# A change to a kernel

A Trainium2 kernel in Tile for eight cores. Each change is traced through the code before it is run; then its result is given, and at the end why.

## The inputs

From the reference program:

~~~python
D_MODEL = 2048
BATCH = 1
SEQ = 512
DEPTH = 2
N_EVEN = (DEPTH + 1) // 2
N_ODD = DEPTH // 2
RMS_EPS = 1e-6
DA_HEADS = 8
DA_QK_DIM = 64
DA_V_DIM = 2 * DA_QK_DIM
DA_WIDTH = DA_HEADS * DA_V_DIM
DA_QK_WIDTH = DA_HEADS * 2 * DA_QK_DIM
DA_QBLOCK = 128
GD_HEADS = 8
GD_DK = 128
GD_DV = 128
GD_WIDTH = GD_HEADS * GD_DV
GD_QKV = 2 * GD_HEADS * GD_DK + GD_WIDTH
GD_CONV = 4
GD_CHUNK = 64
EVEN_MIX = DA_WIDTH + GD_WIDTH
EV_A_END = 2 * DA_QK_WIDTH + 2 * DA_WIDTH
EV_SPLITS = (DA_QK_WIDTH, 2 * DA_QK_WIDTH, 2 * DA_QK_WIDTH + DA_WIDTH, EV_A_END, EV_A_END + GD_QKV, EV_A_END + GD_QKV + GD_WIDTH, EV_A_END + GD_QKV + GD_WIDTH + GD_HEADS)
EVEN_IN = EV_A_END + GD_QKV + GD_WIDTH + 2 * GD_HEADS
SW_HEADS = 32
SW_KV_HEADS = 4
SW_GROUP = SW_HEADS // SW_KV_HEADS
SW_HEAD_DIM = 64
SW_WIDTH = SW_HEADS * SW_HEAD_DIM
SW_KV_WIDTH = SW_KV_HEADS * SW_HEAD_DIM
SW_WINDOW = 128
ODD_SPLITS = (SW_WIDTH, SW_WIDTH + SW_KV_WIDTH, SW_WIDTH + 2 * SW_KV_WIDTH)
def setup_float32(seed: int = 0) -> dict:
    key = jax.random.key(0)
    ks = jax.random.split(key, 21)
    f32 = jnp.float32
    d = D_MODEL
    def nrm(k, shape, s):
        return jax.random.normal(k, shape, f32) * s
    dt = jnp.exp(jax.random.uniform(ks[14], (N_EVEN, GD_HEADS), f32, math.log(1e-3), math.log(1e-1)))
    return {
        'x': nrm(ks[0], (BATCH, SEQ, d), 1.0),
        'c': nrm(ks[1], (BATCH, d), 1.0),
        'norm_w': 1.0 + nrm(ks[2], (DEPTH, d), 0.02),
        'ada_w': nrm(ks[3], (DEPTH, d, 3 * d), 0.5 * d ** -0.5),
        'ada_b': nrm(ks[4], (DEPTH, 3 * d), 0.02),
        'ev_w_in': nrm(ks[5], (N_EVEN, d, EVEN_IN), d ** -0.5),
        'ev_w_out': nrm(ks[6], (N_EVEN, EVEN_MIX, d), EVEN_MIX ** -0.5),
        'ev_lam_q1': nrm(ks[7], (N_EVEN, DA_QK_DIM), 0.1),
        'ev_lam_k1': nrm(ks[8], (N_EVEN, DA_QK_DIM), 0.1),
        'ev_lam_q2': nrm(ks[9], (N_EVEN, DA_QK_DIM), 0.1),
        'ev_lam_k2': nrm(ks[10], (N_EVEN, DA_QK_DIM), 0.1),
        'ev_diff_norm': 1.0 + nrm(ks[11], (N_EVEN, DA_V_DIM), 0.02),
        'ev_conv_w': nrm(ks[12], (N_EVEN, GD_CONV, GD_QKV), GD_CONV ** -0.5),
        'ev_A_log': jnp.log(jax.random.uniform(ks[13], (N_EVEN, GD_HEADS), f32, 1.0, 16.0)),
        'ev_dt_bias': dt + jnp.log(-jnp.expm1(-dt)),
        'ev_delta_norm': 1.0 + nrm(ks[15], (N_EVEN, GD_DV), 0.02),
        'od_w_in': nrm(ks[16], (N_ODD, d, ODD_IN), d ** -0.5),
        'od_w_out': nrm(ks[17], (N_ODD, SW_WIDTH, d), SW_WIDTH ** -0.5),
        'od_sinks': nrm(ks[18], (N_ODD, SW_HEADS), 0.5),
        'final_norm_w': 1.0 + nrm(ks[19], (d,), 0.02),
    }
def setup_float32(seed=0):
    import zlib
    import numpy as np
    out = dict(_drawn_inputs(seed))
    spreads = {}
    factors = {'norm_w': 8.0,
     'ada_b': 3.316,
     'ev_lam_q1': 64.0,
     'ev_lam_k1': 64.0,
     'ev_lam_q2': 8.0,
     'ev_lam_k2': 8.0,
     'ev_diff_norm': 8.0,
     'ev_A_log': 3.03,
     'ev_delta_norm': 8.0,
     'od_sinks': 64.0,
     'final_norm_w': 8.382}
    for name, (base, spread) in spreads.items():
        noise = np.random.default_rng([zlib.crc32(name.encode()), seed]).standard_normal(out[name].shape)
        drawn = base * np.exp(spread * noise) if base else spread * noise
        out[name] = jnp.asarray(drawn.astype(out[name].dtype))
    for name, factor in factors.items():
        out[name] = (out[name] * factor).astype(out[name].dtype)
    return out
def setup_inputs():
    return {k: jnp.asarray(v).astype(jnp.bfloat16) for k, v in setup_float32(0).items()}
~~~

## The kernel

This version passes the check below. Parts that the changes do not touch are left out, as marked.

~~~python
import numpy as np
import ml_dtypes
import concourse.bass as bass
import concourse.tile as tile
from concourse import mybir
BF = mybir.dt.bfloat16
F = mybir.dt.float32
U16 = mybir.dt.uint16
H = mybir.dt.float16
ACT = mybir.ActivationFunctionType
ALU = mybir.AluOpType
AX = mybir.AxisListType.X
GROUPS = [list(range(8))]
EPS = 1e-6
D = 2048
T = 512
KT = 16
NB = 4
def input_shard_spec():
    eight = ("core_a", "core_b", "hbm")
    return {
        "c": (None, eight),
        "ada_w": (None, eight, None),
        "ev_w_out": (None, None, eight),
        "od_w_out": (None, None, eight),
    }
# ... lines 27 to 31 left out
        same = (i[:, None] // (2 * b)) == (i[None, :] // (2 * b))
# ... lines 33 to 73 left out
def kernel(tc: tile.TileContext, ins: dict, outs: list) -> None:
    nc = tc.nc
    out = outs[0]
    V, S, G, PE, SP = nc.vector, nc.scalar, nc.gpsimd, nc.tensor, nc.sync
# ... lines 78 to 86 left out
        def __init__(self, e):
            self.e = e
        def __getattr__(self, name):
            f = getattr(self.e, name)
            if not callable(f):
                return f
            def call(*a, **k):
                r = f(*a, **k)
                if pinned[0] and hasattr(r, "ins"):
                    tc.keep_in_program_order(r)
                return r
            return call
    V, S, G, PE = Eng(V), Eng(S), Eng(G), Eng(PE)
# ... lines 100 to 102 left out
    with contextlib.ExitStack() as es:
# ... lines 104 to 110 left out
        pacc = es.enter_context(tc.psum_pool(name="pacc", bufs=2))
# ... lines 112 to 114 left out
        def ct(shape, dt, name):
            return cst.tile(shape, dt, name=name)
        ph_ = {}
        def wt(shape, dt, name, tag=None):
            return ph_["wk"].tile(shape, dt, name=name, tag=tag or name)
        class _Rot:
            def tile(self, shape, dt, name, tag):
                return ph_["rot"].tile(shape, dt, name=name, tag=tag)
        rot = _Rot()
        def open_phase(name):
            if "es" in ph_:
                ph_["es"].close()
            e = contextlib.ExitStack()
            ph_["wk"] = e.enter_context(tc.tile_pool(name="wk" + name, bufs=1, reuse_waits="tile"))
            ph_["rot"] = e.enter_context(tc.tile_pool(name="rot" + name, bufs=2, reuse_waits="tile"))
            ph_["es"] = e
        def mt(shape, dt, name):
            return mid.tile(shape, dt, name=name)
        def acc(shape=(128, 512), dt=F):
            return pacc.tile(list(shape), dt, name="acc", tag="acc")
        def trp(shape, dt=H):
            return ptr.tile(list(shape), dt, name="trp", tag="trp")
        def dp(shape, dt=F):
            return pd.tile(list(shape), dt, name="dp", tag="dp")
        def lt(shape, dt, name, tag=None):
            return late.tile(shape, dt, name=name, tag=tag or name)
        def gp(shape, dt=F):
            return pg.tile(list(shape), dt, name="gp", tag="gp")
        cT = ct([128, 2], BF, "cT")
        SP.dma_start(out=cT[:], in_=ins["c"][0, :].rearrange("(k p) -> p k", p=128))
        adaw = ins["ada_w"]
        def load_ada(layer, part):
            t = ap_.tile([128, 2, D], BF, name="ada", tag="ada")
            SP.dma_start(out=t[:], in_=adaw[layer, :, part * D:(part + 1) * D].rearrange("(k p) c -> p k c", p=128))
            return t
        pack = ct([128, pack_np.shape[1]], BF, "pack")
        ident = pack[:, 0:128]
        SP.dma_start(out=pack[:, 0:128], in_=pack_d[:, 0:128])
        rows = ct([128, 128], BF, "rows")
        S.dma_start(out=rows[0:32, :], in_=ins["norm_w"][:, :].rearrange("l (k p) -> (l k) p", p=128))
        S.dma_start(out=rows[32:128, :], in_=ins["ada_b"][:, :].rearrange("l (k p) -> (l k) p", p=128))
# ... lines 156 to 159 left out
        S.dma_start(out=fpack[:], in_=fpack_d[:, :])
        xt = []
        for tb in range(NB):
            t = big.tile([128, D], BF, name=f"x{tb}", tag=f"C{tb}")
# ... lines 164 to 168 left out
        def wcol(src, base, width, tilecols, mult=None):
            mult = width if mult is None else mult
            SP.dma_start(
                out=tilecols,
                in_=src[0, :, bass.ds(pid * mult + base, width)].rearrange("(k p) c -> p k c", p=128),
            )
        evw = ins["ev_w_in"]
        odw = ins["od_w_in"]
        w_bq = wp.tile([128, KT, 128], BF, name="w_bq", tag="w4")
        w_bkv = wp.tile([128, 2, KT, 128], BF, name="w_bkv", tag="w8b")
        w_bk, w_bv = w_bkv[:, 0], w_bkv[:, 1]
        w_aqk = wp.tile([128, 2, KT, 128], BF, name="w_aqk", tag="w8")
        w_aq, w_ak = w_aqk[:, 0], w_aqk[:, 1]
        w_nat = wp.tile([128, KT, 384], BF, name="w_nat", tag="w12")
# ... lines 183 to 213 left out
        def late_loads():
            r = [load_ada(0, 2), load_ada(1, 0)]
            w_eo = wp.tile([128, KT, 256], BF, name="w_eo", tag="w_eo")
            SP.dma_start(out=w_eo[:], in_=ins["ev_w_out"][0, :, :].rearrange("(k p) c -> p k c", p=128))
            r += [load_ada(1, 1), load_ada(1, 2)]
            SP.dma_start(out=xown[:], in_=ins["x"][0, :, bass.ds(pid * 256, 256)].rearrange("(t p) c -> p t c", p=128))
            SP.dma_start(out=swc[:], in_=sw_d[bass.ds(pid, 1), :, :, :].rearrange("o a b c -> (o a) b c"))
            SP.dma_start(out=swk[:], in_=swk_d[:, :])
            SP.dma_start(out=sinka[:], in_=sink_d[bass.ds(pid, 1), :, :].rearrange("o p h -> (o p) h"))
            SP.dma_start(out=fw[:], in_=ins["final_norm_w"][bass.ds(pid * 256, 256)].rearrange("(o c) -> o c", o=1).partition_broadcast(128))
            return r, w_eo
        def layer1_loads():
            w_okk = wp.tile([128, KT, 128], BF, name="w_okk", tag="w4")
            w_ov = wp.tile([128, KT, 64], BF, name="w_ov")
            w_oq = wp.tile([128, KT, 256], BF, name="w_oq", tag="w8b")
            w_oz = wp.tile([128, KT, 256], BF, name="w_oz", tag="w8")
            half = pid >> 1
            for i_ in range(2):
                SP.dma_start(out=w_okk[:, :, i_ * 64:(i_ + 1) * 64], in_=odw[0, :, bass.ds(half * 64 + 2048, 64)].rearrange("(k p) c -> p k c", p=128))
            SP.dma_start(out=w_ov[:], in_=odw[0, :, bass.ds(half * 64 + 2304, 64)].rearrange("(k p) c -> p k c", p=128))
            wcol(odw, 0, 256, w_oq[:])
            wcol(odw, 2560, 256, w_oz[:])
            return w_okk, w_ov, w_oq, w_oz
# ... lines 237 to 241 left out
        G.memset(ones_b[:], 1.0)
        def rsqrt(dst, src, scale, shape):
            n = shape[1]
            G.tensor_scalar(dst, src, scale, EPS, op0=ALU.mult, op1=ALU.add)
            G.tensor_tensor(dst, dst, nh[:, 0:n], op=ALU.pow)
# ... lines 247 to 254 left out
        identh = ct([128, 128], H, "identh")
# ... lines 256 to 263 left out
        def gemv(dst_ps, col0, ada):
            for j in range(KT):
                for k in range(2):
                    PE.matmul(dst_ps[:, col0 + j, :], lhsT=ada[:, k, j * 128:(j + 1) * 128], rhs=cond[:, k, :], start=(k == 0), stop=(k == 1))
        def exchange(dst, src, nbytes_pat="R p f -> S p R f"):
            with tc.collective(replica_groups=GROUPS, shared_outs=[dst], sems=1) as cc:
                inc = cc.remote_dma_broadcast_einops(dst, src, remote_sem=cc.sems[0], repeat=nbytes_pat)
                cc.wait_inc(cc.sems[0], inc, acquire=[dst])
# ... lines 272 to 286 left out
        hTt = [big.tile([128, 4, T], H, name=f"hT{i}", tag=f"B{i}") for i in range(4)]
# ... lines 288 to 292 left out
        for tb in range(NB):
            jk = big.tile([128, D], BF, name=f"junk{tb}", tag=f"A{tb}")
# ... lines 295 to 310 left out
        hLt = [big.tile([128, 4, T], H, name=f"hL{i}", tag=f"A{i}") for i in range(4)]
# ... lines 312 to 314 left out
        hf_t = [ap_.tile([128, 4, T], F, name=f"hfa{i}", tag="ada") for i in range(2)]
        hf_t.append(wp.tile([128, 4, T], F, name="hfw", tag="w_eo"))
        hf_all = [hf_t[i // 4][:, i % 4, :] for i in range(12)]
        hf_all += [late.tile([128, T], F, name=f"hfl{i}", tag=t)[:] for i, t in enumerate(("kTa", "qTa", "rhs", "dnz"))]
        def low_part(k):
            dst = hL[k]
            if k % 8 in (2, 5, 7):
                G.tensor_scalar(hf_all[k], hf_all[k], sh0[:, k:k + 1], None, op0=ALU.add)
                G.tensor_tensor(dst, hf_all[k], hT[k], op=ALU.subtract)
            else:
                V.scalar_tensor_tensor(dst, hf_all[k], sh0[:, k:k + 1], hT[k], op0=ALU.add, op1=ALU.subtract)
# ... lines 326 to 339 left out
        def projT(w):
            a = acc()
            for i_, h in enumerate((hT, hL)):
                for k in range(KT):
                    PE.matmul(a[:], lhsT=w[:, k, :], rhs=h[k], start=(i_ == 0 and k == 0), stop=(i_ == 1 and k == KT - 1))
            return a
        cacc = {1: acc(), 0: acc(), 2: gp([128, T])}
        for k in range(KT):
            for s, w in ((1, w_bk), (0, w_bq), (2, w_bv)):
                PE.matmul(cacc[s][:], lhsT=w[:, k, :], rhs=hT[k], start=(k == 0), stop=(k == KT - 1))
        baps = gp([128, NB, 16])
        for k in range(KT):
            for tb in range(NB):
# ... lines 353 to 362 left out
        def conv_branch(s):
            a = cacc[s]
            S.activation(xp[:, s, 3:515], a[:], ACT.Copy)
            cps = gp([128, T])
            for j in range(4):
                PE.matmul(cps[:], lhsT=dg[:, s * 4 + j, :], rhs=xp[:, s, j:j + T], start=(j == 0), stop=(j == 3))
            th = rot.tile([128, T], F, name="cth_", tag="t2")
            S.activation(th[:], cps[:], ACT.Tanh, scale=8.0)
            V.scalar_tensor_tensor(gT[:, s, :], th[:], 1.0, cps[:], op0=ALU.add, op1=ALU.mult)
            if s < 2:
                S.activation(sq[:, s, :], gT[:, s, :], ACT.Square)
        conv_branch(1)
        conv_branch(0)
        conv_branch(2)
        ssps = gp([128, 2, 4])
        for s in range(2):
            for n in range(NB):
# ... lines 380 to 400 left out
        bet = ct([128, 4], F, "bet")
        S.activation(bet[:], ba[:, :, 0], ACT.Tanh, scale=0.5)
        sj = ct([128, 4], F, "sj")
        V.tensor_scalar(bet[:], bet[:], 1.0, 32.0, op0=ALU.add, op1=ALU.mult)
# ... lines 405 to 412 left out
        V.scalar_tensor_tensor(yab[:], ya[:], -1.0, ya[:], op0=ALU.mult, op1=ALU.max)
        S.activation(ey[:, 0:4], yab[:], ACT.Exp, scale=-1.0)
        eal = ct([128, 1], F, "eal")
        S.activation(eal[:], smf[:, 0:1], ACT.Exp)
# ... lines 417 to 421 left out
        V.tensor_scalar(gg[:], gg[:], eal[:, 0:1], -1.0, op0=ALU.mult, op1=ALU.mult)
        gcps = gp([128, 2, 4])
        PE.matmul(gcps[:, 0, :], lhsT=upf, rhs=gg[:], start=True, stop=True)
        PE.matmul(gcps[:, 1, :], lhsT=onesf, rhs=gg[:], start=True, stop=True)
# ... lines 426 to 442 left out
        V.tensor_scalar(ngc[:], gc[:, 0, :], -1.0, None, op0=ALU.mult)
        rowps = gp([128, NB, 128])
        PE.matmul(rowps[:].rearrange("p a b -> p (a b)"), lhsT=onesf, rhs=gup[:].rearrange("p a b -> p (a b)"), start=True, stop=True)
        PE.matmul(rowps[:], lhsT=ident, rhs=imask.unsqueeze(1).to_broadcast([128, NB, 128]), start=False, stop=True, skip_group_check=True)
# ... lines 447 to 450 left out
        for s in range(3):
            tp = trp([128, NB, 128])
            for n in range(NB):
                PE.transpose(tp[:, n, :], gT[:, s, n * 128:(n + 1) * 128], identh[:])
            t = (lt if s == 0 else wt)([128, NB, 128], H, f"nat{s}")
            if s == 0:
                S.activation(t[:], tp[:], ACT.Copy)
            else:
                V.tensor_copy(t[:], tp[:])
            nat.append(t)
        qn, kn, vn = nat
        rhs = lt([128, NB, 2, 128], H, "rhs")
        kd = lt([128, NB, 128], H, "kd")
        for n in range(NB):
            V.tensor_scalar(rhs[:, n, 0, :], vn[:, n, :], irk[:, n:n + 1], None, op0=ALU.mult)
            V.tensor_scalar(rhs[:, n, 1, :], kn[:, n, :], eg[:, n:n + 1], None, op0=ALU.mult)
            V.tensor_scalar(kd[:, n, :], kn[:, n, :], edec[:, n:n + 1], None, op0=ALU.mult)
        kkps = gp([128, NB, 128])
        qkps = gp([128, NB, 128])
        for n in range(NB):
            sl = slice(n * 128, (n + 1) * 128)
# ... lines 472 to 481 left out
        def m1_part(i_):
            m1ps = dp([128, 16, 2])
            gemv(m1ps, 0, ada_late[i_])
            V.tensor_reduce(m1[:, 16 * i_:16 * i_ + 16], m1ps[:], axis=AX, op=ALU.add)
        m1_part(0)
        m1_part(1)
        def rep2(m):
            return m.unsqueeze(1).to_broadcast([128, 2, 128])
        def hn(hf, t):
            return t[:, 2 * hf:2 * hf + 2, :]
        X, Y = [None, None], [None, None]
        for hf in range(2):
            Y[hf] = lrot.tile([128, 2, 128], H, name=f"Y{hf}", tag=f"Y{hf}")
            V.tensor_tensor(Y[hf][:], hn(hf, Nm), rep2(pack[:, 128:256]), op=ALU.mult)
            V.tensor_tensor(Y[hf][:], Y[hf][:], rep2(ident), op=ALU.add)
            tp = trp([128, 2, 128])
            for n in range(2):
                PE.transpose(tp[:, n, :], Y[hf][:, n, :], identh[:])
            X[hf] = lrot.tile([128, 2, 128], H, name=f"X{hf}", tag=f"X{hf}")
            S.activation(X[hf][:], tp[:], ACT.Copy)
        for lv in range(1, 7):
            for hf in range(2):
                q2 = gp([128, 2, 128])
                for n in range(2):
                    PE.matmul(q2[:, n, :], lhsT=Nm[:, 2 * hf + n, :], rhs=X[hf][:, n, :], start=True, stop=True)
                Q = lrot.tile([128, 2, 128], H, name=f"Q{hf}", tag=f"Q{hf}")
                V.tensor_tensor(Q[:], q2[:], rep2(pack[:, 128 * (1 + lv):128 * (2 + lv)]), op=ALU.mult)
                yps = gp([128, 2, 128])
                for n in range(2):
                    PE.matmul(yps[:, n, :], lhsT=Q[:, n, :], rhs=Y[hf][:, n, :], start=True, stop=True)
                if lv < 6:
                    xps = gp([128, 2, 128])
                    PE.matmul(xps[:].rearrange("p a b -> p (a b)"), lhsT=ident, rhs=X[hf][:].rearrange("p a b -> p (a b)"), start=True, stop=True)
                    for n in range(2):
                        PE.matmul(xps[:, n, :], lhsT=Y[hf][:, n, :], rhs=Q[:, n, :], start=False, stop=True, skip_group_check=True)
                    X[hf] = lrot.tile([128, 2, 128], H, name=f"X{hf}", tag=f"X{hf}")
                    S.activation(X[hf][:], xps[:], ACT.Copy)
                Yn = lrot.tile([128, 2, 128], H, name=f"Y{hf}", tag=f"Y{hf}")
                V.tensor_tensor(Yn[:], yps[:], Y[hf][:], op=ALU.add)
# ... lines 521 to 523 left out
        for n in range(NB):
            uw = gp([128, 256])
            PE.matmul(uw[:], lhsT=Y[n // 2][:, n % 2, :], rhs=rhs[:, n, :, :].rearrange("p a b -> p (a b)"), start=True, stop=True)
            V.tensor_scalar(un[:, n, :], uw[:, 0:128], sj[:, n:n + 1], None, op0=ALU.mult)
            S.activation(wn[:, n, :], uw[:, 128:256], ACT.Copy, scale=sjn[:, n:n + 1])
        m1_part(2)
        m1_part(3)
        AT = lt([128, NB, 128], H, "AT")
        GT = lt([128, NB, 128], H, "GT")
        St = [None]
        oF = ap_.tile([128, NB, 2, 128], F, name="oF", tag="ada")
        ss2 = [ct([128, 2], F, f"ss2_{n}") for n in range(NB)]
        def gdn_pre(n):
            if n < NB - 1:
                kda = gp([128, 128])
                PE.matmul(kda[:], lhsT=wn[:, n, :], rhs=kd[:, n, :], start=True, stop=True)
                V.scalar_tensor_tensor(AT[:, n, :], identf, gl[:, n:n + 1], kda[:], op0=ALU.mult, op1=ALU.add)
            gps = gp([128, 128])
            PE.matmul(gps[:], lhsT=qn[:, n, :], rhs=egd[:, n, :], start=True, stop=False)
            PE.matmul(gps[:], lhsT=wn[:, n, :], rhs=qkm[:, n, :], start=False, stop=True)
            S.activation(GT[:, n, :], gps[:], ACT.Copy)
        def gdn_seq(n):
            if n < NB - 1:
                sps = gp([128, 128])
                PE.matmul(sps[:], lhsT=kd[:, n, :], rhs=un[:, n, :], start=True, stop=(n == 0))
                if n > 0:
                    PE.matmul(sps[:], lhsT=AT[:, n, :], rhs=St[n][:], start=False, stop=True)
                st = lt([128, 128], H, f"st{n}")
                V.tensor_copy(st[:], sps[:])
                St.append(st)
            ops = gp([128, 128])
            PE.matmul(ops[:], lhsT=qkm[:, n, :], rhs=un[:, n, :], start=True, stop=(n == 0))
            if n > 0:
                PE.matmul(ops[:], lhsT=GT[:, n, :], rhs=St[n][:], start=False, stop=True)
            S.activation(oF[:, n, 1, :], ops[:], ACT.Copy, scale=rq[:, n:n + 1])
            jk2 = lrot.tile([128, 128], BF, name="jk2", tag="jk2")
            S.activation(jk2[:], ops[:], ACT.Square, scale=rq[:, n:n + 1], accum_out=ss2[n][:, 1:2])
        SK = lt([128, 2, T], H, "SK", "kTa")
        SQ = lt([128, 2, T], H, "SQ", "qTa")
        KL = lt([128, T], H, "KL")
        half = (slice(0, 64), slice(64, 128))
        a = projT(w_ak)
        for m in range(2):
            S.activation(SK[half[m], m, :], a[half[m], :], ACT.Copy)
            V.tensor_tensor(KL[half[m], :], a[half[m], :], SK[half[m], m, :], op=ALU.subtract)
            V.tensor_copy(SK[half[1 - m], m, :], SK[half[m], m, :])
        a = projT(w_aq)
        for m in range(2):
            S.activation(SQ[half[m], m, :], a[half[m], :], ACT.Copy)
            V.tensor_tensor(SQ[half[1 - m], m, :], a[half[m], :], SQ[half[m], m, :], op=ALU.subtract)
        daB = ct([128, T], F, "daB")
        bps = trp([128, T], F)
        PE.matmul(bps[:], lhsT=dac[:, 0:128], rhs=dac[:, 512:1024], start=True, stop=True)
        PE.matmul(bps[:, 384:512], lhsT=ident, rhs=causal, start=False, stop=True, skip_group_check=True)
        S.activation(daB[:], bps[:], ACT.Copy)
        lps_ = {}
        def log_pe(qb):
            nk = (qb + 1) * 128
            qs = slice(qb * 128, nk)
            lps_[qb] = []
            for m in range(2):
                sps = dp([128, T])
                PE.matmul(sps[:, 0:nk], lhsT=SQ[:, m, qs], rhs=SK[:, m, 0:nk], start=True, stop=True)
                PE.matmul(sps[:, 0:nk], lhsT=SQ[half[m], m, qs], rhs=KL[half[m], 0:nk], start=False, stop=True, skip_group_check=True)
                lps_[qb].append(sps)
        def log_sm(qb):
# ... lines 590 to 593 left out
            for m in range(2):
# ... lines 595 to 598 left out
                p = lrot.tile([128, T], H, name=f"p{m}", tag=f"p{m}")
                S.activation(p[:, 0:nk], sps[:, 0:nk], ACT.Exp, bias=mx[:, m:m + 1], scale=-1.0, accum_out=lsum[:, m:m + 1])
                pm.append(p)
            return pm, lsum
        def da_am(qb, pm, lsum):
            nk = (qb + 1) * 128
            rl = ct([128, 2], F, f"rl{qb}")
            V.reciprocal(rl[:], lsum[:])
            cc_ = ct([128, 1], F, f"cc{qb}")
            V.scalar_tensor_tensor(cc_[:], lsum[:, 0:1], nlam[:, 0:1], rl[:, 1:2], op0=ALU.mult, op1=ALU.mult)
            am = lrot.tile([128, T], H, name="am", tag="am")
            V.scalar_tensor_tensor(am[:, 0:nk], pm[1][:, 0:nk], cc_[:, 0:1], pm[0][:, 0:nk], op0=ALU.mult, op1=ALU.add)
            return am, rl
        def da_tr(qb, am):
            tp = trp([128, NB, 128])
            for kb in range(qb + 1):
                PE.transpose(tp[:, kb, :], am[:, kb * 128:(kb + 1) * 128], identh[:])
            aT = lt([128, qb + 1, 128], H, f"aT{qb}")
            S.activation(aT[:, 0:qb + 1, :], tp[:, 0:qb + 1, :], ACT.Copy)
            return aT
        def da_out(qb, aT, rl):
            oy = gp([128, 128])
            ops = oy[:]
            for kb in range(qb + 1):
                PE.matmul(ops, lhsT=aT[:, kb, :], rhs=va[:, kb, :], start=(kb == 0), stop=(kb == qb))
            S.activation(oF[:, qb, 0, :], ops, ACT.Copy, scale=rl[:, 0:1])
            jk2 = lrot.tile([128, 128], BF, name="jk2", tag="jk2")
            S.activation(jk2[:], ops, ACT.Square, scale=rl[:, 0:1], accum_out=ss2[qb][:, 0:1])
        r2s = [ct([128, 2], F, f"r2_{n}") for n in range(NB)]
        def fin_a(n):
            V.tensor_scalar(r2s[n][:], ss2[n][:], 1.0 / 128, EPS, op0=ALU.mult, op1=ALU.add)
            tc.keep_in_program_order(G.tensor_tensor(r2s[n][:], r2s[n][:], nh[:, 0:2], op=ALU.pow))
        def fin_b(n, yt):
            yn = lrot.tile([128, 2, 128], H, name="yn", tag="yn")
            tp = acc([128, 2, 128], H)
            for i_ in range(2):
                V.scalar_tensor_tensor(yn[:, i_, :], oF[:, n, i_, :], r2s[n][:, i_:i_ + 1], dnz[:, n, i_, :], op0=ALU.mult, op1=ALU.mult)
            for i_ in range(2):
                PE.transpose(tp[:, i_, :], yn[:, i_, :], identh[:])
            V.tensor_copy(yt[:], tp[:])
        nrs = ct([128, 2, 128], H, "nrs")
        V.tensor_scalar(nrs[:, 0, :], nrm[:, 0, :], 0.4, None, op0=ALU.mult)
# ... lines 641 to 644 left out
        def nat_mm(tb, k0, k1):
            if k0 == 0:
                nat_acc[tb] = acc([128, 384])
            a = nat_acc[tb]
            for k in range(k0, k1):
                PE.matmul(a[:], lhsT=hT[k][:, tb * 128:(tb + 1) * 128], rhs=w_nat[:, k, :], start=(k == 0), stop=(k == KT - 1))
        def nat_ev(tb):
            a = nat_acc[tb]
            S.activation(va[:, tb, :], a[:, 0:128], ACT.Copy)
            zt = rot.tile([128, 256], F, name="zt", tag="x1")
            S.activation(zt[:], a[:, 128:384], ACT.Tanh, scale=0.5)
            V.scalar_tensor_tensor(dnz[:, tb, :, :].rearrange("p a b -> p (a b)"), zt[:], 1.0, a[:, 128:384], op0=ALU.add, op1=ALU.mult)
            V.tensor_tensor(dnz[:, tb, :, :], dnz[:, tb, :, :], nrs[:], op=ALU.mult)
        open_phase("C")
        w_okk, w_ov, w_oq, w_oz = layer1_loads()
        m1all = ct([128, 8, 64], F, "m1all")
        exchange(m1all[:], m1[:])
        xoT = wt([128, 2, T], BF, "xoT")
        for t in range(2):
            tp = trp([128, NB, 128], BF)
            for n in range(NB):
                PE.transpose(tp[:, n, :], xown[:, n, t * 128:(t + 1) * 128], ident)
            V.tensor_copy(xoT[:, t, :].rearrange("p (a b) -> p a b", a=NB), tp[:])
        def bcast(cc, i_, pairs):
            tot = 0
            for dst, src, pat in pairs:
                tot += cc.remote_dma_broadcast_einops(dst, src, remote_sem=cc.sems[i_], repeat=pat)
                tc.keep_in_program_order(cc.last_trigger)
            cc.wait_inc(cc.sems[i_], tot, acquire=[d for d, _, _ in pairs])
        P4, P3 = "R p t f -> S p R t f", "R p f -> S p R f"
        yall = [big.tile([128, 8, 2, 128], H, name=f"yall{n}", tag=f"C{n}") for n in range(NB)]
        uall = [big.tile([128, 8, 2, 128], H, name=f"uall{n}", tag=f"A{n}") for n in range(NB)]
        sall = [ct([128, 8], F, f"sall{n}") for n in range(NB)]
        x1n = wt([128, NB, 256], H, "x1n")
        with tc.collective(replica_groups=GROUPS, shared_outs=[t[:] for t in yall + uall] + [t[:] for t in sall], sems=8) as cc:
            def send(n):
                yt = mid.tile([128, 2, 128], H, name=f"yt{n}")
                fin_b(n, yt)
                bcast(cc, n, [(yall[n][:], yt[:], P4)])
            def op_mm(n):
                a = acc([128, 2, 128])
                for t in range(2):
                    i_ = 0
                    for src in (1, 0):
                        for r in range(8):
                            PE.matmul(a[:, t, :], lhsT=w_eo[:, src * 8 + r, t * 128:(t + 1) * 128], rhs=yall[n][:, r, src, :], start=(i_ == 0), stop=(i_ == 15))
                            i_ += 1
                return a
            def op_u(n, a):
                x1 = rot.tile([128, 2, 128], F, name="x1", tag="x1")
                u = mid.tile([128, 2, 128], H, name=f"u{n}")
                sq1 = rot.tile([128, 2, 128], BF, name="sq1", tag="sq1")
                for t in range(2):
                    V.scalar_tensor_tensor(x1[:, t, :], a[:, t, :], md["g0"][:, t:t + 1], xoT[:, t, n * 128:(n + 1) * 128], op0=ALU.mult, op1=ALU.add)
                for t in range(2):
                    V.tensor_scalar(u[:, t, :], x1[:, t, :], md["sc1"][:, t:t + 1], None, op0=ALU.mult)
                inc = cc.remote_dma_broadcast_einops(uall[n][:], u[:], remote_sem=cc.sems[4 + n], repeat=P4)
                tc.keep_in_program_order(cc.last_trigger)
                S.activation(sq1[:], x1[:], ACT.Square)
                x1h = rot.tile([128, 2, 128], H, name="x1h", tag="x1h")
                S.activation(x1h[:], x1[:], ACT.Copy)
                return inc, sq1, x1h
            def op_s(n, inc, sq1, x1h):
                s1ps = gp([128, 1])
                for t in range(2):
                    PE.matmul(s1ps[:], lhsT=sq1[:, t, :], rhs=ones_b[:], start=(t == 0), stop=(t == 1))
                s1 = ct([128, 1], F, f"s1_{n}")
                V.tensor_copy(s1[:], s1ps[:])
                inc += cc.remote_dma_broadcast_einops(sall[n][:], s1[:], remote_sem=cc.sems[4 + n], repeat="R p f -> S p (R f)")
                tc.keep_in_program_order(cc.last_trigger)
                cc.wait_inc(cc.sems[4 + n], inc, acquire=[uall[n][:], sall[n][:]])
                tp = trp([128, 2, 128])
                for t in range(2):
                    PE.transpose(tp[:, t, :], x1h[:, t, :], identh[:])
                S.activation(x1n[:, n, :].rearrange("p (a b) -> p a b", a=2), tp[:], ACT.Copy)
                return s1
            md = {}
            prs, st8 = {}, {}
            def proj_b(n):
                U = [uall[n][:, k // 2, k % 2, :] for k in range(KT)]
                aB = gp([128, 192])
                for k in range(KT):
                    PE.matmul(aB[:, 0:128], lhsT=w_okk[:, k, :], rhs=U[k], start=(k == 0), stop=True, skip_group_check=True)
                    PE.matmul(aB[:, 128:192], lhsT=U[k], rhs=w_ov[:, k, :], start=False, stop=True, skip_group_check=True)
                st8[n] = aB
            def proj_a(n):
                U = [uall[n][:, k // 2, k % 2, :] for k in range(KT)]
                aA = acc([128, 4, 128])
                for k in range(KT):
                    for g in range(4):
                        PE.matmul(aA[:, g, :], lhsT=groups[g][:, k, :], rhs=U[k], start=(k == 0 and g == 0), stop=True, skip_group_check=True)
                prs[n] = aA
            lb = []
            def mods():
                m1r = ct([128, 64], F, "m1r")
                V.tensor_reduce(m1r[:], m1all[:].rearrange("p r f -> p f r"), axis=AX, op=ALU.add)
                V.tensor_tensor(m1r[:], m1r[:], rowsT[:, 64:128], op=ALU.add)
                sc1 = ct([128, 16], F, "sc1")
                V.scalar_tensor_tensor(sc1[:], m1r[:, 32:48], 1.0, nwT[1], op0=ALU.add, op1=ALU.mult)
                own = ct([128, 3, 2], F, "own")
                V.tensor_copy(own[:, 0, :], m1r[:, bass.ds(vpid * 2, 2)])
                V.tensor_copy(own[:, 1, :], m1r[:, bass.ds(vpid * 2 + 48, 2)])
                V.tensor_copy(own[:, 2, :], sc1[:, bass.ds(vpid * 2, 2)])
                g0own, g1own, sc1own = own[:, 0, :], own[:, 1, :], own[:, 2, :]
                sh1 = ct([128, 16, 2], H, "sh1")
                V.tensor_copy(sh1[:, :, 0], m1r[:, 16:32])
                V.tensor_tensor(sh1[:, :, 1], m1r[:, 16:32], sh1[:, :, 0], op=ALU.subtract)
                g1d = wt([128, 2, 128], F, "g1d")
                for t in range(2):
                    V.tensor_scalar(g1d[:, t, :], identf, g1own[:, t:t + 1], None, op0=ALU.mult)
                grp = trp([128, 256], F)
                PE.matmul(grp[:], lhsT=onesf, rhs=g1d[:].rearrange("p a b -> p (a b)"), start=True, stop=True)
                g1row = ct([128, 256], F, "g1row")
                V.tensor_copy(g1row[:], grp[:])
                md.update(g0=g0own, sc1=sc1own, sh1=sh1, g1row=g1row)
            def key_bias(pr):
                lps = gp([128, 2, 256])
                PE.matmul(lps[:], lhsT=ident, rhs=wmask.unsqueeze(1).to_broadcast([128, 2, 256]), start=True, stop=True)
                for hh in range(2):
                    PE.matmul(lps[:, hh, :], lhsT=swc[:, pr + 2 * hh, :], rhs=swk[:], start=False, stop=True, skip_group_check=True)
                t_ = lt([128, 2, 256], F, f"lb{pr}", ("kTa", "qTa")[pr])
                S.activation(t_[:], lps[:], ACT.Copy)
                lb.append(t_)
            mss, ris, rrows, irhs = [], [], [], []
            def row_scale(n):
                ms = ct([128, 2], F, f"ms{n}")
                ri = ct([128, 2], F, f"ri{n}")
                V.tensor_reduce(ms[:, 0:1], sall[n][:], axis=AX, op=ALU.add)
                V.tensor_scalar(ms[:, 1:2], ms[:, 0:1], 1.0 / D, EPS, op0=ALU.mult, op1=ALU.add)
                G.tensor_tensor(ri[:, 0:1], ms[:, 1:2], nh[:, 0:1], op=ALU.pow)
                mss.append(ms)
                ris.append(ri)
            def rows1(n):
                rd = rot.tile([128, 2, 128], H, name="rd", tag="rd")
                V.tensor_scalar(rd[:, 0, :], identh[:], ris[n][:, 0:1], None, op0=ALU.mult)
                V.tensor_scalar(rd[:, 1, :], identh[:], ris[n][:, 0:1], mss[n][:, 1:2], op0=ALU.mult, op1=ALU.mult)
                rps = gp([128, 2, 128])
                PE.matmul(rps[:].rearrange("p a b -> p (a b)"), lhsT=onesh[:], rhs=rd[:].rearrange("p a b -> p (a b)"), start=True, stop=True)
                rrow = wt([128, 128], F, f"rrow{n}")
                S.activation(rrow[:], rps[:, 0, :], ACT.Copy)
                irh = wt([2, 128], H, f"irh{n}")
                S.activation(irh[:], rps[0:2, 1, :], ACT.Copy)
                rrows.append(rrow)
                irhs.append(irh)
            lg, am, aT = {}, {}, {}
            def A2(n):
                am[n] = da_am(n, *lg[n])
            def B(n):
                aT[n] = da_tr(n, am[n][0])
            def C(n):
                da_out(n, aT[n], am[n][1])
                fin_a(n)
            def L(n):
                lg[n] = log_sm(n)
            log_pe(0)
            L(0)
            nat_mm(0, 0, KT)
            nat_ev(0)
            nat_mm(1, 0, KT)
            pinned[0] = True
            log_pe(1)
            A2(0)
            B(0)
            gdn_seq(0)
            nat_mm(2, 0, 3)
            L(1)
            C(0)
            gdn_pre(1)
            nat_ev(1)
            log_pe(2)
            gdn_seq(1)
            send(0)
            nat_mm(2, 3, 7)
            A2(1)
            B(1)
            L(2)
            nat_mm(2, 7, 11)
            C(1)
            gdn_pre(2)
            log_pe(3)
            gdn_seq(2)
            send(1)
            nat_mm(2, 11, KT)
            A2(2)
            B(2)
            L(3)
            nat_ev(2)
            nat_mm(3, 0, 4)
            C(2)
            gdn_pre(3)
            gdn_seq(3)
            nat_mm(3, 4, 10)
            A2(3)
            B(3)
            send(2)
            nat_mm(3, 10, KT)
            mods()
            nat_ev(3)
            C(3)
            oa = op_mm(0)
            send(3)
            us = op_u(0, oa)
            for n in range(1, NB):
                oa = op_mm(n)
                op_s(n - 1, *us)
                if n < 3:
                    key_bias(n - 1)
                us = op_u(n, oa)
            sh1 = md["sh1"]
            groups = [w_oq[:, :, 0:128], w_oq[:, :, 128:256], w_oz[:, :, 0:128], w_oz[:, :, 128:256], w_okk[:]]
            shps = gp([128, 5, 2])
            for g, w in enumerate(groups):
                for k in range(KT):
                    PE.matmul(shps[:, g, :], lhsT=w[:, k, :], rhs=sh1[:, k, :], start=(k == 0), stop=(k == KT - 1))
            vbps = gp([2, 64])
            for k in range(KT):
                PE.matmul(vbps[:], lhsT=sh1[:, k, :], rhs=w_ov[:, k, :], start=(k == 0), stop=(k == KT - 1))
            s1 = op_s(3, *us)
            row_scale(0)
            bc = ct([128, 5], F, "bc")
            V.tensor_reduce(bc[:], shps[:], axis=AX, op=ALU.add)
            bch = ct([128, 2, 5], H, "bch")
            V.tensor_copy(bch[:, 0, :], bc[:])
            V.tensor_tensor(bch[:, 1, :], bc[:], bch[:, 0, :], op=ALU.subtract)
            proj_b(0)
            row_scale(1)
            row_scale(2)
            tp = trp([2, 5, 128])
            for g in range(5):
                PE.transpose(tp[:, g, :], bch[:, :, g], identh[:])
            bl = ct([2, 5, 128], H, "bl")
            V.tensor_copy(bl[:], tp[:])
            vb = ct([2, 64], H, "vb")
            V.tensor_copy(vb[:], vbps[:])
            rows1(0)
            proj_a(0)
            row_scale(3)
            for n in range(1, NB):
                rows1(n)
            pinned[0] = False
        w_oo = wp.tile([128, KT, 256], BF, name="w_oo", tag="w12")
        V.tensor_copy(w_oo[:, 0, 0:1], s1[:])
        SP.dma_start(out=w_oo[:], in_=ins["od_w_out"][0, :, :].rearrange("(k p) c -> p k c", p=128))
        g1row = md["g1row"]
        sks = ct([128, 4], F, "sks")
        V.scalar_tensor_tensor(sks[:], smf[:, 2:6], -1.0, sinka[:], op0=ALU.mult, op1=ALU.subtract)
        y1all = [big.tile([128, 8, 2, 128], H, name=f"y1all{n}", tag=f"B{n}") for n in range(NB)]
        fall = [ap_.tile([128, 2, 8, 256], BF, name=f"fall{n}", tag="ada") for n in range(2)]
        fall = [fall[n // 2][:, n % 2] for n in range(NB)]
        fsall = [ct([128, 8], F, f"fsall{n}") for n in range(NB)]
        kTs, vns = [], []
        with tc.collective(replica_groups=GROUPS, shared_outs=[t[:] for t in y1all] + fall + [t[:] for t in fsall], sems=8) as cc:
            def evac(n):
                aA, aB, rrow, irh = prs[n], st8[n], rrows[n], irhs[n]
                PE.matmul(aB[:, 0:128], lhsT=bl[:, 4, :], rhs=irh[:], start=False, stop=True, skip_group_check=True)
                PE.matmul(aB[:, 128:192], lhsT=irh[:], rhs=vb[:], start=False, stop=True, skip_group_check=True)
                for g in range(4):
                    PE.matmul(aA[:, g, :], lhsT=bl[:, g, :], rhs=irh[:], start=False, stop=True, skip_group_check=True)
                kT = wt([128, 128], H, f"kT{n}")
                V.tensor_tensor(kT[:], aB[:, 0:128], rrow[:], op=ALU.mult)
                kTs.append(kT)
                vn1 = wt([128, 64], H, f"vn1_{n}")
                S.activation(vn1[:], aB[:, 128:192], ACT.Copy, scale=ris[n][:, 0:1])
                vns.append(vn1)
                qT1 = rot.tile([128, 2, 128], H, name="qT1", tag="qT1")
                rb2 = rrow[:].unsqueeze(1).to_broadcast([128, 2, 128])
                V.tensor_tensor(qT1[:], aA[:, 0:2, :], rb2, op=ALU.mult)
                zz = rot.tile([128, 2, 128], F, name="zz", tag="zz")
                V.tensor_tensor(zz[:], aA[:, 2:4, :], rb2, op=ALU.mult)
                szT = rot.tile([128, 2, 128], F, name="szT", tag="szT")
                S.activation(szT[:], zz[:], ACT.Tanh, scale=0.5)
                prs[n] = qT1, zz, szT
            def gate(n):
                qT1, zz, szT = prs[n]
                V.scalar_tensor_tensor(szT[:], szT[:], 1.0, zz[:], op0=ALU.add, op1=ALU.mult)
            pws = {}
            def scores(n):
                lo = 128 if n == 0 else 0
                b0 = lo // 128
                qT1 = prs[n][0]
                ps_ = rot.tile([128, 4, 256], H, name="pw", tag="pw")
                pws[n] = ps_
                mx = ct([128, 4], F, f"mw{n}")
                ls1 = ct([128, 4], F, f"lw{n}")
                nm = ct([128, 4], F, f"nm{n}")
                lgt = []
                for pr in range(2):
                    sps = dp([128, 2, 256])
                    for hh in range(2):
                        hp = pr * 64
                        for b in range(b0, 2):
                            PE.matmul(sps[:, hh, b * 128:(b + 1) * 128], lhsT=qT1[hp:hp + 64, hh, :], rhs=kTs[n - 1 + b][hp:hp + 64, :], start=True, stop=True)
                    lgt.append(sps)
                for pr in range(2):
                    sps = lgt[pr]
                    for hh in range(2):
                        h = pr + 2 * hh
                        V.tensor_tensor_reduce(sps[:, hh, lo:], sps[:, hh, lo:], lb[pr][:, hh, lo:], -0.125, sks[:, h:h + 1], ALU.add, ALU.min, nm[:, h:h + 1])
                        S.activation(ps_[:, h, lo:], sps[:, hh, lo:], ACT.Exp, bias=nm[:, h:h + 1], scale=-1.0, accum_out=ls1[:, h:h + 1])
                V.tensor_tensor(mx[:], nm[:], sks[:], op=ALU.subtract)
                S.activation(mx[:], mx[:], ACT.Exp)
                V.tensor_tensor(ls1[:], ls1[:], mx[:], op=ALU.add)
                V.reciprocal(ls1[:], ls1[:])
                for h in range(4):
                    V.tensor_scalar(ps_[:, h, lo:], ps_[:, h, lo:], ls1[:, h:h + 1], None, op0=ALU.mult)
            def transp(n):
                b0 = 1 if n == 0 else 0
                pT = rot.tile([128, 2, 4, 128], H, name="pT", tag="pT")
                tp = trp([128, 2, 4, 128])
                for b in range(b0, 2):
                    for h in range(4):
                        PE.transpose(tp[:, b, h, :], pws[n][:, h, b * 128:(b + 1) * 128], identh[:])
                if b0 == 0:
                    S.activation(pT[:, 0], tp[:, 0], ACT.Copy)
                V.tensor_copy(pT[:, 1], tp[:, 1])
                pws[n] = pT
            def values(n):
                b0 = 1 if n == 0 else 0
                pT, szT = pws[n], prs[n][2]
                y1 = mid.tile([128, 2, 128], H, name=f"y1_{n}")
                for par in range(2):
                    op_ = gp([128, 2, 128])
                    o = op_[par * 64:(par + 1) * 64]
                    for b in range(b0, 2):
                        PE.matmul(o, lhsT=vns[n - 1 + b][:], rhs=pT[:, b, par::2, :], start=(b == b0), stop=(b == 1))
                    V.scalar_tensor_tensor(y1[par * 64:(par + 1) * 64], o, 0.5, szT[par * 64:(par + 1) * 64], op0=ALU.mult, op1=ALU.mult)
                bcast(cc, n, [(y1all[n][:], y1[:], P4)])
            oac = {}
            def out_mm(n, k0, k1):
                if k0 == 0:
                    oac[n] = acc([128, 256])
                for k in range(k0, k1):
                    PE.matmul(oac[n][:], lhsT=y1all[n][:, k // 2, k % 2, :], rhs=w_oo[:, k, :], start=(k == 0), stop=(k == KT - 1))
            def out_post(n):
                x2 = rot.tile([128, 256], F, name="x2", tag="x2")
                V.tensor_tensor(x2[:], oac[n][:], g1row[:], op=ALU.mult)
                V.tensor_tensor(x2[:], x2[:], x1n[:, n, :], op=ALU.add)
                jk3 = rot.tile([128, 256], BF, name="jk3", tag="sq1")
                sfs = ct([128, 1], F, f"sf{n}")
                S.activation(jk3[:], x2[:], ACT.Square, accum_out=sfs[:])
                sf = mid.tile([128, 256], BF, name=f"sfx{n}")
                V.tensor_tensor(sf[:], x2[:], fw[:], op=ALU.mult)
                bcast(cc, 4 + n, [(fall[n], sf[:], P3), (fsall[n][:], sfs[:], "R p f -> S p (R f)")])
            def final(n):
                rf = ct([128, 2], F, f"rf{n}")
                V.tensor_reduce(rf[:, 0:1], fsall[n][:], axis=AX, op=ALU.add)
                rsqrt(rf[:, 1:2], rf[:, 0:1], 1.0 / D, [128, 1])
                V.tensor_scalar(fall[n], fall[n], rf[:, 1:2], None, op0=ALU.mult)
                SP.dma_start(out=out[0, n * 128:(n + 1) * 128, :], in_=fall[n].rearrange("p a b -> p (a b)"))
            pinned[0] = True
            evac(0)
            proj_b(1)
            gate(0)
            for n in range(NB):
                scores(n)
                if n + 1 < NB:
                    proj_a(n + 1)
                else:
                    out_mm(n - 1, 0, KT)
                    out_post(n - 1)
                transp(n)
                if n + 1 < NB:
                    evac(n + 1)
                if 0 < n < NB - 1:
                    out_mm(n - 1, 0, 8)
                values(n)
                if n + 1 < NB:
                    gate(n + 1)
                if n + 2 < NB:
                    proj_b(n + 2)
                if 0 < n < NB - 1:
                    out_mm(n - 1, 8, KT)
                    out_post(n - 1)
            final(0)
            final(1)
            out_mm(3, 0, KT)
            out_post(3)
            final(2)
            final(3)
            pinned[0] = False
        ph_["es"].close()
~~~

## The check

Each version is built for the chip and then run in the instruction-level simulator with its race detector on. The run must end, and the outputs must be finite and agree with the reference within bounds. A version can fail by a data race, a semaphore race, a deadlock, NaN or inf, wrong values, a read of memory that it has not written, or a refusal by the build. The simulator fills memory that was never written with NaN and refuses most reads of bytes that still belong to an earlier tile. Tile gives a tile its slot at its first write; tiles of one tag take their slots in the order in which the code first writes them, while other ready work may be reordered; a deadlock over slots is found when the kernel is built.

## Change 1, to the kernel above

~~~diff
--- before.py
+++ after.py
@@ -818,6 +818,7 @@
             A2(1)
             B(1)
             L(2)
+            mods()
             nat_mm(2, 7, 11)
             C(1)
             gdn_pre(2)
@@ -833,49 +834,55 @@
             C(2)
             gdn_pre(3)
             gdn_seq(3)
+            groups = [w_oq[:, :, 0:128], w_oq[:, :, 128:256], w_oz[:, :, 0:128], w_oz[:, :, 128:256], w_okk[:]]
+            sh1 = md["sh1"]
+            shps = gp([128, 5, 2])
+            vbps = gp([2, 64])
+            def shift_mm(g):
+                for k in range(KT):
+                    if g < 5:
+                        PE.matmul(shps[:, g, :], lhsT=groups[g][:, k, :], rhs=sh1[:, k, :], start=(k == 0), stop=(k == KT - 1))
+                    else:
+                        PE.matmul(vbps[:], lhsT=sh1[:, k, :], rhs=w_ov[:, k, :], start=(k == 0), stop=(k == KT - 1))
+            for g in range(3):
+                shift_mm(g)
             nat_mm(3, 4, 10)
             A2(3)
             B(3)
             send(2)
+            for g in range(3, 6):
+                shift_mm(g)
             nat_mm(3, 10, KT)
-            mods()
             nat_ev(3)
             C(3)
             oa = op_mm(0)
             send(3)
             us = op_u(0, oa)
-            for n in range(1, NB):
-                oa = op_mm(n)
-                op_s(n - 1, *us)
-                if n < 3:
-                    key_bias(n - 1)
-                us = op_u(n, oa)
-            sh1 = md["sh1"]
-            groups = [w_oq[:, :, 0:128], w_oq[:, :, 128:256], w_oz[:, :, 0:128], w_oz[:, :, 128:256], w_okk[:]]
-            shps = gp([128, 5, 2])
-            for g, w in enumerate(groups):
-                for k in range(KT):
-                    PE.matmul(shps[:, g, :], lhsT=w[:, k, :], rhs=sh1[:, k, :], start=(k == 0), stop=(k == KT - 1))
-            vbps = gp([2, 64])
-            for k in range(KT):
-                PE.matmul(vbps[:], lhsT=sh1[:, k, :], rhs=w_ov[:, k, :], start=(k == 0), stop=(k == KT - 1))
-            s1 = op_s(3, *us)
-            row_scale(0)
             bc = ct([128, 5], F, "bc")
             V.tensor_reduce(bc[:], shps[:], axis=AX, op=ALU.add)
             bch = ct([128, 2, 5], H, "bch")
             V.tensor_copy(bch[:, 0, :], bc[:])
             V.tensor_tensor(bch[:, 1, :], bc[:], bch[:, 0, :], op=ALU.subtract)
-            proj_b(0)
+            for n in range(1, NB):
+                oa = op_mm(n)
+                if n == 3:
+                    proj_b(0)
+                op_s(n - 1, *us)
+                if n < 3:
+                    key_bias(n - 1)
+                us = op_u(n, oa)
+                if n == 1:
+                    tp = trp([2, 5, 128])
+                    for g in range(5):
+                        PE.transpose(tp[:, g, :], bch[:, :, g], identh[:])
+                    bl = ct([2, 5, 128], H, "bl")
+                    V.tensor_copy(bl[:], tp[:])
+                    vb = ct([2, 64], H, "vb")
+                    V.tensor_copy(vb[:], vbps[:])
+            s1 = op_s(3, *us)
+            row_scale(0)
             row_scale(1)
             row_scale(2)
-            tp = trp([2, 5, 128])
-            for g in range(5):
-                PE.transpose(tp[:, g, :], bch[:, :, g], identh[:])
-            bl = ct([2, 5, 128], H, "bl")
-            V.tensor_copy(bl[:], tp[:])
-            vb = ct([2, 64], H, "vb")
-            V.tensor_copy(vb[:], vbps[:])
             rows1(0)
             proj_a(0)
             row_scale(3)
@@ -940,6 +947,8 @@
                     for hh in range(2):
                         h = pr + 2 * hh
                         V.tensor_tensor_reduce(sps[:, hh, lo:], sps[:, hh, lo:], lb[pr][:, hh, lo:], -0.125, sks[:, h:h + 1], ALU.add, ALU.min, nm[:, h:h + 1])
+                    for hh in range(2):
+                        h = pr + 2 * hh
                         S.activation(ps_[:, h, lo:], sps[:, hh, lo:], ACT.Exp, bias=nm[:, h:h + 1], scale=-1.0, accum_out=ls1[:, h:h + 1])
                 V.tensor_tensor(mx[:], nm[:], sks[:], op=ALU.subtract)
                 S.activation(mx[:], mx[:], ACT.Exp)
@@ -972,7 +981,7 @@
             oac = {}
             def out_mm(n, k0, k1):
                 if k0 == 0:
-                    oac[n] = acc([128, 256])
+                    oac[n] = (gp if n == 2 else acc)([128, 256])
                 for k in range(k0, k1):
                     PE.matmul(oac[n][:], lhsT=y1all[n][:, k // 2, k % 2, :], rhs=w_oo[:, k, :], start=(k == 0), stop=(k == KT - 1))
             def out_post(n):
@@ -989,8 +998,11 @@
                 rf = ct([128, 2], F, f"rf{n}")
                 V.tensor_reduce(rf[:, 0:1], fsall[n][:], axis=AX, op=ALU.add)
                 rsqrt(rf[:, 1:2], rf[:, 0:1], 1.0 / D, [128, 1])
-                V.tensor_scalar(fall[n], fall[n], rf[:, 1:2], None, op0=ALU.mult)
-                SP.dma_start(out=out[0, n * 128:(n + 1) * 128, :], in_=fall[n].rearrange("p a b -> p (a b)"))
+                fl = fall[n].rearrange("p a b -> p (a b)")
+                V.tensor_scalar(fl[:, 0:1280], fl[:, 0:1280], rf[:, 1:2], None, op0=ALU.mult)
+                S.activation(fl[:, 1280:], fl[:, 1280:], ACT.Copy, scale=rf[:, 1:2])
+                SP.dma_start(out=out[0, n * 128:(n + 1) * 128, 0:1280], in_=fl[:, 0:1280])
+                nc.scalar.dma_start(out=out[0, n * 128:(n + 1) * 128, 1280:], in_=fl[:, 1280:])
             pinned[0] = True
             evac(0)
             proj_b(1)
@@ -1000,21 +1012,23 @@
                 if n + 1 < NB:
                     proj_a(n + 1)
                 else:
-                    out_mm(n - 1, 0, KT)
-                    out_post(n - 1)
+                    out_mm(1, 0, KT)
+                    out_mm(2, 0, KT)
                 transp(n)
                 if n + 1 < NB:
                     evac(n + 1)
-                if 0 < n < NB - 1:
-                    out_mm(n - 1, 0, 8)
+                if n == 2:
+                    out_mm(0, 0, 8)
                 values(n)
                 if n + 1 < NB:
                     gate(n + 1)
                 if n + 2 < NB:
                     proj_b(n + 2)
-                if 0 < n < NB - 1:
-                    out_mm(n - 1, 8, KT)
-                    out_post(n - 1)
+                if n == 2:
+                    out_mm(0, 8, KT)
+                if n == 3:
+                    for m in range(3):
+                        out_post(m)
             final(0)
             final(1)
             out_mm(3, 0, KT)
~~~

### Trace

1. The diff, hunk by hunk.
 - `mods()` moves from after `nat_mm(3, 10, KT)` to after `L(2)`. It reads `m1all` and writes the `ct` tiles `m1r`, `sc1`, `own`, `sh1`, `g1row`, the phase tile `g1d`, and one `trp` bank.
 - `groups`, `sh1`, `shps`, `vbps` move to after `gdn_seq(3)`. `shift_mm(0..2)` runs there and `shift_mm(3..5)` after `send(2)`. Two `gp` banks live longer.
 - `bc`/`bch` move to after `op_u(0)`. `proj_b(0)` moves into trip n=3 before `op_s(2)`. `bl`, `vb` and their `trp` move to the end of trip n=1.
 - `scores`: both `tensor_tensor_reduce` of a pair now precede both `Exp`.
 - `out_mm(2)` takes `gp` instead of `acc`.
 - `final`: columns 0:1280 go through V and SP, columns 1280: through S and an ACT-queue DMA.
 - Tail loop: `out_mm(0)` goes to n=2, `out_mm(1)` and `out_mm(2)` to n=3 before `transp(3)`, and `out_post(0..2)` follow `values(3)`.

2. PSUM slot counts. Only `pacc` with `bufs=2` is printed; the other pool lines are left out. The passing code bounds them.
 - Old order: `shps` and `vbps` are written, then `op_s(3)` writes `s1ps`, while `bc` (the read of `shps`) follows `V.tensor_copy(s1[:], s1ps[:])` on V. Three `gp` tiles are therefore live at once, so `pg` >= 3.
 - `log_pe(1)` fills two `dp` tiles before `L(1)`, with `B(0)`'s S copy in between, so `pd` >= 2; `trp` >= 1.
 - The Trainium skill's PSUM page gives 8 banks: 2+3+2+1 = 8, so `pg` is 3, `pd` 2 and `ptr` 1.
 - Is the reuse strict rotation? In the old code `aB` of `proj_b(0)` stays live until `evac(0)`, while `rows1(0..3)` writes four more `gp` tiles. A strict rotation by 3 would return to `aB`'s slot and lock. So slots come from a free pool.

3. `mods()` early. Who writes what it reads?
 - `exchange(m1all[:], m1[:])` stands before the collective, and its `cc.wait_inc(..., acquire=[dst])` orders the V reduce of `m1all`. `m1` comes from `m1_part(0..3)`, all earlier in code and the same on every core, so no core waits on something another core sends later.
 - `rowsT[:, 64:128]` and `nwT[1]` are set in left-out lines above.
 - `grp = trp(...)`: the earlier `trp` is `B(1)`'s, freed by the S copy into `aT1`; the next is `B(2)`'s, which waits for `V.tensor_copy(g1row[:], grp[:])`. On PE the `grp` matmul waits for `g1d` from V. V's earlier work, `L(2)`, needs `log_pe(2)`, already earlier on PE. No loop arises.
 - `g1d` has its own tag and `md` is filled before `op_u(0)`. Closed.

4. `shift_mm`. Are its weights there?
 - `layer1_loads()` fills `w_okk`, `w_ov`, `w_oq`, `w_oz`. Their tags `w4`, `w8b`, `w8` earlier held `w_bq`, `w_bkv`, `w_aqk`, last read in `cacc` and `projT(w_ak)`, `projT(w_aq)`, all before this point on PE.
 - `sh1 = md["sh1"]` follows `mods()`. `groups` in the same function scope still serves `proj_a`'s closure; the five entries are the same.
 - Flags: each column group g runs k=0 with start and k=15 with stop before the next opens. A start clears the bits of the bank and not the data, so groups 0..2 keep their finished sums across `nat_mm(3, 4, 10)`, `B(3)` and `send(2)`, which write other banks. `vbps` is a separate bank.

5. Does holding `shps` and `vbps` starve `gp`?
 - `gdn_seq(3)` has n = 3, so it writes only `ops`, freed by two S reads. `shps` is first written at `shift_mm(0)` and `vbps` at `shift_mm(5)`. Between them `A2(3)`, `B(3)`, `send(2)` use `trp` and `acc`, no `gp`.
 - `C(3)`: `oy` is the third live tile. 3 of 3; it fits, and S frees it with the `oF` copy and the `Square`.
 - After `op_u(0)`, `bc` on V frees `shps`; its PE writers are all earlier than `op_mm(0)`.
 - Trip n=1: `s1ps` and then `lps` of `key_bias(0)` against `vbps`: at most 3 live. `vb` is copied only after `bl`, whose transposes come after `key_bias(0)` on PE. Does `lps` have to wait for `vbps`? No: with a free pool it takes the slot of `oy` or `shps`, or `s1ps` after the V copy.
 - Trip n=2: `vbps` is free. Trip n=3: `aB` of `proj_b(0)`, then `s1ps`: 2. Later `s1ps(3)` and `rps` pass through the two others. Closed by counting.

6. The `trp` bank with one slot in the op loop.
 - n=1, PE: `op_mm(1)`, `s1ps`, transposes of `x1h`(0), `key_bias(0)`, five transposes of `bch`. The last wait for `S.activation(x1n[:, 0, :]...)`, which depends only on PE work already done.
 - n=2: `op_s(1)`'s transposes wait for V's `bl` copy. V has `op_u(1)` before it, which needs `op_mm(1)`, earlier on PE. No cycle.
 - `bch` is written by V before the loop. `bl` and `vb` are first read in `evac`, long after.

7. `proj_b(0)` at n=3 reads `uall[0]`. The wait for `cc.sems[4]` with `acquire=[uall[n][:], sall[n][:]]` is in `op_s(0)`, at trip 1. Every core sends both parts at or before trip 1, so arrival does not depend on this core's trip 3. Within `aB`, only k=0 of the first half has start; the second half finds clear bits and overwrites, and the later ones accumulate.

8. `scores`. `nm[:, h]` for h = pr and pr+2 are separate columns; each `Exp` reads its own `sps[:, hh, lo:]` after the V write in the same bank. S and V touch the same tile one after the other, since Tile serializes a bank between engines.

9. Tail, `acc` with 2 slots. `proj_a(3)` at n=2 is read out in `evac(3)`. `out_mm(0)` then takes one slot and `out_mm(1)` at n=3 the other. `out_mm(2)` takes a `gp`. `values(3)` adds two `gp`: 3 of 3, because the last `aB`, of `proj_b(3)` at n=1, ended at `evac(3)`. `out_mm(3)` waits for `out_post(0)` on V, which stands earlier in program order, as does the PE work that V needs before it.
 - `out_mm(2)` reads `y1all[2]`, sent in `values(2)` on every core before its trip 3. No cross-core cycle.
 - `out_mm(0)` is split as 0..8 and 8..16 around `values(2)`, which writes `gp` banks; the partial sum stays.
 - `x2` and `jk3` rotate over two slots; three `out_post` calls in sequence reuse a slot only after its V and S reads.
 - `final(0)` needs `out_post(0)` from all cores, and all three `out_post` calls precede it everywhere; `out_post(3)` is needed first by `final(3)`.

10. `final`. `fl` is a [128, 2048] view of contiguous bytes. 1280 + 768 = 2048, so all columns are scaled once and stored once. V and S write disjoint columns; both read `rf[:, 1:2]` written by G's `pow`. `S.activation(... ACT.Copy, scale=rf[:, 1:2])` takes a [128,1] scale, bf16 in and out in SBUF, legal for ScalarE. `nc.scalar.dma_start` bypasses the pin wrapper but depends on the S result through Tile; the ACT queue is an HWDGE queue and the copy does not cast. The `acquire` of `fall[n]` and `fsall[n]` covers the new S reader too, since it is a later access of the same tile.

11. Semaphores: each `cc.sems[i]` keeps its increments and its one wait; only the positions of triggers shift, identically on all cores.

12. Weighing. The riskiest new access is the `gp` pool at `C(3)`, with `shps` and `vbps` held over it, and at `key_bias(0)`, with `vbps` held over it. It closes because three slots are forced by the passing order and `bc` frees `shps` before `op_s(0)`'s V work. The next is `out_mm(2)` in `gp` beside `values(3)`, exactly three. No fault was met, so the forecast is that the version passes; the residual doubt is the left-out pool lines.

Verdict before the run: it passes the check (chance of passing: 86 in 100).

### Result

The version passed the check.

## Why change 1 passed

A near version deadlocked:

~~~text
concourse.bass_interp.DeadlockException: Deadlock detected!
Tile acc_2725 (needed by I-2726, InstMatmult from kernel.py::94) is waiting for a slot of tag 'acc' (without tag= or offset=, a tile's tag is its name) of pool 'pacc' (bufs=2); all of that tag's slots are held by acc_2649, acc_2708.
If the tiles on a line above must be live at the same time, raise bufs= for their tag or give some of them another tag.
Core 0, ins I-2727, InstMatmult from kernel.py::94 deadlocked waiting for instruction I-2726, InstMatmult from kernel.py::94 to start in instruction I-2727
[cut]
~~~

From that version to this one:

~~~diff
--- before.py
+++ after.py
@@ -982,5 +982,5 @@
             def out_mm(n, k0, k1):
                 if k0 == 0:
-                    oac[n] = acc([128, 256])
+                    oac[n] = (gp if n == 2 else acc)([128, 256])
                 for k in range(k0, k1):
                     PE.matmul(oac[n][:], lhsT=y1all[n][:, k // 2, k % 2, :], rhs=w_oo[:, k, :], start=(k == 0), stop=(k == KT - 1))
~~~

The place most likely to break is trip n=3 of the tail loop. `out_mm(0, 0, 8)` took an `acc` slot at n=2, `out_mm(1, 0, KT)` takes the other, and pool `pacc` is opened with `bufs=2`. The change puts `out_post(0)`, the reader that frees the first slot, after `values(3)`.

With `acc` for `out_mm(2)`, its first matmul waits for a slot. `pinned[0] = True` keeps PE in program order, so the transposes of `transp(3)` and the matmuls of `values(3)` stand behind it. V's copy in `transp(3)` needs those transposes, and `out_post(0)` follows that copy on V: a cycle.

The near version differs only in that line, and its message fits: `acc_2725` waits while `acc_2649` and `acc_2708` hold both slots, and `I-2727` waits for `I-2726`. These are likely the tiles of `out_mm(2)`, `out_mm(0)` and `out_mm(1)`; the message does not name the calls.

`(gp if n == 2 else acc)` breaks the cycle. The last `aB` ended in `evac(3)`, so `out_mm(2)` and the two `op_` tiles of `values(3)` make at most three `gp` tiles. `out_mm(3)` again takes `acc`, but after `out_post(0)` in the code.

The rule is that a tile beyond its tag's slots waits for a release; it comes from the message and the printed `bufs=2`.

On a chip. No chip run of this version is shown, and a pass in the simulator leaves that open.

The trace in hindsight. Step 9 decided it: two `acc` slots for `out_mm(0)` and `out_mm(1)`, a `gp` for `out_mm(2)`, and `out_mm(3)` behind `out_post(0)`. It did not spell out the pinned PE and V cycle that a third `acc` would close. 

Step 2 rested on left-out pool lines, but its lower bounds 2+3+2+1 fill the 8 banks, so three `gp` slots follow. Step 3 took `rowsT` and `nwT` from left-out lines. The pass settles, for the simulator, the doubts over holding `shps` and `vbps` across `C(3)` and over the early `mods()`.

To carry over. When a reader that frees a PSUM tile is moved later on program-ordered engines, count the tiles of its tag written before that reader, and check whether the reader depends on work queued behind the write that would wait for a slot.
